# A change to a kernel

A Trainium2 kernel in raw Bass. Each change is traced through the code before it is run; then its result is given, and at the end why.

## The inputs

From the reference program:

~~~python
D_MODEL = 1024
BATCH = 1
SEQ = 128
DEPTH = 1
DEC_BATCH = 1
DEC_SEQ = 128
PAST_LEN = 128
GRID_W = 64
N_HEADS_ATT = 8
N_KV_HEADS = 2
GQA_GROUP = N_HEADS_ATT // N_KV_HEADS
DH_ATT = 64
D_ATT = N_HEADS_ATT * DH_ATT
ROPE_THETA = 10000.0
Q_BLOCK = 128
N_HEADS_M = 4
DH_M = 128
D_M = N_HEADS_M * DH_M
CHUNK = 128
D_MIX = D_ATT + D_M
N_GATE_COLS = 4 * N_HEADS_M
P_IN = D_ATT + 2 * N_KV_HEADS * DH_ATT + 4 * D_M + N_GATE_COLS
N_EXPERTS = 64
TOP_K = 8
N_GROUPS = 8
TOPK_GROUPS = 4
D_EXPERT = 256
ROUTED_SCALE = 2.5
TOKEN_BLOCK = 128
EPS = 1e-6
NEG_INIT = -1e30
kernel_name = "hybrid_mlstm_gqa_moe_diffusion_step"
_drawn_inputs = setup_inputs
def setup_inputs(seed: int = 0) -> dict:
    key = jax.random.key(seed)
    ks = jax.random.split(key, 32)
    nrm = lambda i, shape, s=1.0: jax.random.normal(ks[i], shape, jnp.float32) * s
    d = D_MODEL
    return {
        "x_prompt": nrm(0, (BATCH, SEQ, d)),
        "x_sample": nrm(1, (DEC_BATCH, DEC_SEQ, d)),
        "cache_attn_k": nrm(2, (DEC_BATCH, DEPTH, N_KV_HEADS, PAST_LEN, DH_ATT)),
        "cache_attn_v": nrm(3, (DEC_BATCH, DEPTH, N_KV_HEADS, PAST_LEN, DH_ATT)),
        "state_mlstm_c": nrm(4, (DEC_BATCH, DEPTH, 2, N_HEADS_M, DH_M, DH_M), 0.1),
        "state_mlstm_n": nrm(5, (DEC_BATCH, DEPTH, 2, N_HEADS_M, DH_M), 0.1),
        "state_mlstm_m": nrm(6, (DEC_BATCH, DEPTH, 2, N_HEADS_M), 0.5),
        "c": nrm(7, (DEC_BATCH, d)),
        "c_ctx": nrm(8, (d,)),
        "w_mod": nrm(9, (DEPTH, d, 6 * d), 0.3 * d ** -0.5),
        "b_mod": nrm(10, (DEPTH, 6 * d), 0.02),
        "norm1_w": 1.0 + nrm(11, (DEPTH, d), 0.05),
        "norm2_w": 1.0 + nrm(12, (DEPTH, d), 0.05),
        "w_in": nrm(13, (DEPTH, d, P_IN), d ** -0.5),
        "q_norm_w": 1.0 + nrm(14, (DEPTH, DH_ATT), 0.05),
        "k_norm_w": 1.0 + nrm(15, (DEPTH, DH_ATT), 0.05),
        "b_gates": nrm(16, (DEPTH, 2, 2, N_HEADS_M), 0.1) + jnp.array([0.0, 3.0], jnp.float32)[None, :, None, None],
        "m_norm_w": 1.0 + nrm(17, (DEPTH, D_M), 0.05),
        "w_out": nrm(18, (DEPTH, D_MIX, d), D_MIX ** -0.5),
        "router_w": nrm(19, (DEPTH, d, N_EXPERTS), d ** -0.5),
        "router_bias": nrm(20, (DEPTH, N_EXPERTS), 0.01),
        "w_gate": nrm(21, (DEPTH, N_EXPERTS, d, D_EXPERT), d ** -0.5),
        "w_up": nrm(22, (DEPTH, N_EXPERTS, d, D_EXPERT), d ** -0.5),
        "w_down": nrm(23, (DEPTH, N_EXPERTS, D_EXPERT, d), D_EXPERT ** -0.5),
        "ws_gate": nrm(24, (DEPTH, d, D_EXPERT), d ** -0.5),
        "ws_up": nrm(25, (DEPTH, d, D_EXPERT), d ** -0.5),
        "ws_down": nrm(26, (DEPTH, D_EXPERT, d), D_EXPERT ** -0.5),
    }
def setup_inputs(seed=0):
    import zlib
    import numpy as np
    out = dict(_drawn_inputs(seed))
    spreads = {}
    factors = {'cache_attn_k': 4.052,
     'cache_attn_v': 4.055,
     'state_mlstm_c': 5.06,
     'state_mlstm_n': 8.0,
     'state_mlstm_m': 7.33,
     'q_norm_w': 8.0,
     'm_norm_w': 8.0,
     'router_bias': 2.764}
    for name, (base, spread) in spreads.items():
        noise = np.random.default_rng([zlib.crc32(name.encode()), seed]).standard_normal(out[name].shape)
        drawn = base * np.exp(spread * noise) if base else spread * noise
        out[name] = __import__('jax').numpy.asarray(drawn.astype(out[name].dtype))
    for name, factor in factors.items():
        out[name] = (out[name] * factor).astype(out[name].dtype)
    return out
~~~

## The kernel

This version passes the check below. Parts that the changes do not touch are left out, as marked.

~~~python
from contextlib import ExitStack
import numpy as np
import concourse.bass as bass
from concourse import mybir
F32 = mybir.dt.float32
F32R = mybir.dt.float32r
I32 = mybir.dt.int32
ALU = mybir.AluOpType
ACT = mybir.ActivationFunctionType
AX = mybir.AxisListType
P = 128
NST = 2
D = 1024
# ... lines 14 to 17 left out
NE, TOPK, NG, TOPG = 64, 8, 8, 4
GE = NE // NG
FE = 256
JF = FE // P
# ... lines 22 to 33 left out
CAP = 64
SMALL = 32
N_FIXED, N_BIG = 8, 40
PAIR, QUAD = 2, 4
# ... lines 38 to 40 left out
NSLOT = 4
NTILE = 3 * NSLOT
# ... lines 43 to 48 left out
TURNS = 2
STEPS, GROUPS = 6 + 10 * TURNS, 3 + 5 * TURNS
CH = 4096
UNITS = NE // NSLOT
QUAD_UNITS = {12 // 2 * it + 2 + j for it in range(TURNS) for j in range(2)} | {UNITS - 2, UNITS - 1}
# ... lines 54 to 68 left out
PLACE, REPLACES, NTH = place_tiles()
def build(nc, t, o, overflow_at=CAP):
    ctx = ExitStack()
    with ctx:
        early = ExitStack()
        late = ExitStack()
        def sb(name, shape, dt=F32, where=ctx):
            return where.enter_context(nc.sbuf_tensor(name, shape, dt))
        def sem(name):
            return ctx.enter_context(nc.semaphore(name))
        def bc(ap, axis, shape):
            return ap.unsqueeze(axis).to_broadcast(shape)
        bank = [ctx.enter_context(nc.psum_tensor(f"bank{b}", [P, 512], F32)) for b in range(8)]
# ... lines 82 to 96 left out
        where, fills, drains, before = {}, {}, {}, {}
# ... lines 98 to 114 left out
        def evacuated(eng, name):
            eng.wait_ge(drained[where[name]], drains[name])
# ... lines 117 to 127 left out
        xt = sb("xt", [P, NST, D])
# ... lines 129 to 132 left out
        gb = sb("gb", [P, NST, D])
# ... lines 134 to 241 left out
        ptone = sb("ptone", [P, 2, NST * P], F32R, where=late)
        gslot = sb("gslot", [P, 2], where=late)
# ... lines 244 to 246 left out
        actT = sb("actT", [P, JF, 2 * CAP], where=late)
# ... lines 248 to 253 left out
        yhi = sb("yhi", [P, 2, 512], F32R, where=late)
        ylo = sb("ylo", [P, 2, 512], F32R, where=late)
# ... lines 256 to 260 left out
        outb = xn[:, :].rearrange("p (s d) -> p s d", s=NST)
# ... lines 262 to 289 left out
        kw_ready = sem("kw_ready")
# ... lines 291 to 297 stand in the diff
        sort_consts, place_ready, turns_filled, turns_copied = (
# ... lines 299 to 304 left out
        sg_filled, sg_copied = sem("sg_filled"), sem("sg_copied")
# ... lines 306 to 312 stand in the diff
        x_filled, x_copied = sem("xe_filled"), sem("xe_copied")
# ... lines 314 to 316 left out
        a_filled, a_copied = sem("a_filled"), sem("a_copied")
# ... lines 318 to 324 stand in the diff
            ins.then_inc(s, 1)
# ... lines 326 to 372 left out
        def rest_of_weights(eng, c):
            eng.wait_ge(w_upper, ORDER.index(c) + 1)
            eng.tensor_tensor(proj_rest(c), proj_weights(c), proj_upper(c).bitcast(F32),
                              ALU.subtract).then_inc(first_rest if c == 1 else w_rest, 1)
        WOUT_PARTS = [slice(0, 2), slice(2, 4), slice(4, 8)]
        def rest_of_wout(eng, part):
            eng.wait_ge(wout_upper, part + 1)
            v = WOUT_PARTS[part]
            eng.tensor_tensor(wout_lo[:, v, :], wout[:, v, :], wout_hi[:, v, :].bitcast(F32),
                              ALU.subtract).then_inc(wout_rest, 1)
# ... lines 383 to 394 left out
        down_dram = t["w_down"][0].rearrange("e (p j) n -> e p (j n)", j=JF)
        def tile_of(kind, par, part, j):
            return 4 * part + j if kind == QUAD else 6 * par + 2 * part + j
# ... lines 398 to 403 stand in the diff
        def weights_ready(pe, kind, par, part, j, unit, again):
            i = tile_of(kind, par, part, j)
            if again:
                pe.wait_ge(tile_loaded[i], unit * 16 + (PLACE.count(i) * 16 + 16))
            else:
                g = unit_of(kind, par, unit) * NTILE + i
                pe.wait_ge(tile_loaded[PLACE[g]], NTH[g] * 16)
        block = ctx.enter_context(nc.Block())
        @block.sync
        def _(sp):
            def chunk_free(i):
                if isinstance(last_use[i], str):
                    product(sp, last_use[i])
                else:
                    sp.wait_ge(chunk_used, last_use[i])
            def load_chunk(i):
                if i >= 4:
                    chunk_free(i - 4)
                for src, off, w in loads[i]:
                    kk, n = src.shape[1], src.shape[2]
                    dst = chunk(i)[:, 0:kk * w].rearrange("p (k n) -> p k n", k=kk)[:, :, off:off + n]
                    sp.dma_start(dst, src).then_inc(chunk_loaded[i % 4], 16)
            def load_wout(half, after):
                product(sp, after)
                v = slice(4 * half, 4 * half + 4)
                sp.dma_start(wout[:, v, :], t["w_out"][0].rearrange("(k p) n -> p k n", p=P)[:, v, :]).then_inc(wout_loaded[half], 16)
            sp.dma_start(ccol[:, 0, :], t["c_ctx"].rearrange("(p k) -> p k", k=KD)).then_inc(c_loaded, 16)
            sp.dma_start(ccol[:, 1, :], t["c"][0].rearrange("(p k) -> p k", k=KD)).then_inc(c_loaded, 16)
            def load_tile(g, e):
                unit, i = divmod(g, NTILE)
                part = i // 4 if unit in QUAD_UNITS else i % 6 // 2
                sp.dma_start(tile(PLACE[g]), (gate_dram, up_dram, down_dram)[part][e]).then_inc(tile_loaded[PLACE[g]], 16)
            def load_first(g):
                unit, i = divmod(g, NTILE)
# ... lines 438 to 457 left out
            sp.wait_ge(wout_half_used, 1)
            for i in (5, 6, 9, 10):
                load_first(i)
            sp.wait_ge(hm_ready, 2)
            sp.wait_ge(state_out, 16 * 6)
            load_first(2)
            product(sp, "y1b")
# ... lines 465 to 495 stand in the diff
                    released(REPLACES[g])
                    load_tile(g, experts[i % 4 if unit in QUAD_UNITS else 2 * (i // 6) + i % 2])
            def experts_of(unit):
                return [expert_at(NSLOT * unit + j) for j in range(NSLOT)]
            refill(1, range(NSLOT, 2 * NSLOT), first=len(FILL) - NTILE)
            sp.wait_ge(order_ready, 1)
            for unit in range(2, UNITS - 1):
                refill(unit, experts_of(unit))
# ... lines 504 to 530 stand in the diff
            with sp.If(cnt > overflow_at):
                refill_round(1)
                for r in range(2, ROUNDS):
# ... lines 534 to 541 stand in the diff
                then_wait(pool, "pool", pool_done, ins)
# ... lines 543 to 590 left out
            def load_max_rows(s):
                pool.dma_start(dec[s].rearrange("p (d h) q -> p d (h q)", d=2),
                               bm_dram[:, s, :, :].rearrange("d h q -> d (h q)").partition_broadcast(P)).then_inc(bm_loaded[s], 16)
# ... lines 594 to 605 stand in the diff
            pool.dma_start(gb[:, :, :], g1_dram.partition_broadcast(P)).then_inc(g1_loaded, 16)
# ... lines 607 to 610 left out
            pool.tensor_tensor(g2, g2, brow[:, 1, :], ALU.add).then_inc(g2_biased, 1)
# ... lines 612 to 618 stand in the diff
                               pattern=[[1, P]], channel_multiplier=-1).then_inc(late_consts, 1)
# ... lines 620 to 628 left out
            for it in range(TURNS):
                pool.memset(below_cap[:, 24 * it + 8:24 * it + 16], float(SMALL - CAP)).then_inc(sort_consts, 1)
# ... lines 631 to 643 left out
            for s in range(NST):
# ... lines 645 to 653 stand in the diff
            with pool.If(cnt > overflow_at):
                add_residual(1)
        @block.tensor
        def _(pe):
            mm = nc.tensor.matmul
# ... lines 659 to 938 left out
            mm(ps[0:NE, 0:1], chosen[:, 0, :].bitcast(F32), ones[:, 0:1], start=True, stop=False)
            complete("counts", mm(ps[0:NE, 0:1], chosen[:, 1, :].bitcast(F32), ones[:, 0:1], start=False, stop=True))
# ... lines 941 to 952 stand in the diff
                                 ident[0:MR, r:r + 1].to_broadcast([MR, P]), rsb[:, row, :], start=True, stop=True)
                    ins.then_inc(g2_spread, 1)
            def shared_up():
                pe.wait_ge(ws_loaded, 32)
                shared_product(bank[7], EW).then_inc(su_filled, 1)
# ... lines 958 to 983 left out
            def gather(q, group):
                if q == 0:
                    pe.wait_ge(one_ready, group + 1)
                    pe.wait_ge(posm_ready, 1)
                if q == 3:
                    pe.wait_ge(x_copied, group * 4 + 1)
# ... lines 990 to 1002 left out
            def gate_up(kind, par, n, unit, group, again, spread=False):
                w = P // kind
                opening = not again and unit == 0
                if par == 0:
                    pe.wait_ge(x_copied, group * 4 + (3 if opening else 4))
                    pe.wait_ge(t_copied, n + 1)
                for part in range(2):
                    for j in range(kind):
                        weights_ready(pe, kind, par, part, j, unit, again)
                    for k in range(KD):
                        if opening and par == 0 and part == 0 and k == 6:
                            pe.wait_ge(x_copied, group * 4 + 4)
                        for j in range(kind):
                            weights = weights_of(kind, par, part, j, unit, again).rearrange("p (k f) -> p k f", k=KD)
                            slots = slice(par * P + j * w, par * P + (j + 1) * w)
                            ins = mm(bank[6][j * w:(j + 1) * w, part * FE:(part + 1) * FE], xe[:, k, slots],
                                     weights[:, k, :], start=(k == 0), stop=(k == KD - 1))
                    ins.then_inc((gate_used, e_filled)[part], 1)
# ... lines 1021 to 1052 stand in the diff
                        pe.wait_ge(t_copied, n + 2)
                    for f in range(JF):
                        for j in range(kind):
                            weights = weights_of(kind, par, 2, j, unit, again).rearrange("p (j n) -> p j n", j=JF)
                            ins = mm(bank[4 + h][j * w:(j + 1) * w, :], actT[:, f, j * w:(j + 1) * w],
                                     weights[:, f, 512 * h:512 * h + 512], start=(f == 0), stop=(f == JF - 1))
                    ins.then_inc(y_filled, 1)
            def activations_turned(n_pair):
                pe.wait_ge(e_act, n_pair + 1)
# ... lines 1062 to 1064 left out
            def turn_slots():
# ... lines 1066 to 1072 left out
                mm(bank[3][0:1, NE:2 * NE], count_col[:, :], place[:, :], start=True, stop=True).then_inc(order_filled, 1)
# ... lines 1074 to 1078 left out
            def two_steps(kind, e, n, group, unit, following, gates=gate_s, before=True, starts=False, shared=None, ends=False,
                          again=False):
# ... lines 1081 to 1087 stand in the diff
                slots_to_tokens(kind, 1, e + kind, gates)
                if starts:
                    sort_slots()
                down(kind, 0, n, unit, group, last, again)
                if shared == "gate":
                    shared_gate()
                elif shared == "rest":
                    shared_up()
                gate_up(kind, 1, n + 1, unit, group, again, spread=ends)
# ... lines 1097 to 1103 stand in the diff
                    pe.wait_ge(sact_ready, 1)
                if not last:
                    gather(0, group + 1)
                activations_turned(n + 1)
                if ends:
                    combine(0, n, halves=(1,))
                if not last:
                    for q in range(1, 4):
                        gather(q, group + 1)
                if shared == "rest":
                    shared_down()
# ... lines 1115 to 1121 stand in the diff
                gather(2, 0)
                pe.wait_ge(gate_ready, 1)
# ... lines 1124 to 1128 left out
                for it in range(TURNS):
                    two_steps(QUAD, 24 * it + 8, 10 * it + 4, 5 * it + 2, 6 * it + 2, PAIR, shared=("gate", "rest")[it])
                    for i in range(4):
# ... lines 1132 to 1138 stand in the diff
                    gather(q, groups)
                slots_to_tokens(PAIR, 0, 0, gate_s)
                two_steps(PAIR, 0, steps, groups, units, PAIR, before=False, again=True)
# ... lines 1142 to 1158 stand in the diff
            act.dma_start(bnr[0:6 * KD, :], t["b_mod"][0].rearrange("(r q) -> r q", q=P)).then_inc(col_loaded, 16)
            act.dma_start(bnr[6 * KD:7 * KD, :], t["norm1_w"][0].rearrange("(r q) -> r q", q=P)).then_inc(col_loaded, 16)
            act.dma_start(bnr[7 * KD:8 * KD, :], t["norm2_w"][0].rearrange("(r q) -> r q", q=P)).then_inc(col_loaded, 16)
            act.dma_start(xt[:, 0, :], t["x_prompt"][0]).then_inc(x_loaded, 16)
            act.dma_start(xt[:, 1, :], t["x_sample"][0]).then_inc(x_loaded, 16)
            act.wait_ge(c_loaded, 32)
            A(cexp[:, :, :], ccol[:, :, :], ACT.Exp, scale=-1.0).then_inc(c_exp, 1)
            def token_norm():
                for s in range(NST):
                    act.wait_ge(x_loaded, 32)
                    A(xn[:, s * D:s * D + D], xt[:, s, :], ACT.Square, accum_out=ss[:, 0, s:s + 1]).then_inc(sq_ready, 1)
                act.wait_ge(ms_ready, 1)
# ... lines 1171 to 1180 stand in the diff
                act.wait_ge(x2_first, s + 1)
                act.wait_ge(x2_squared, (2, 5)[s])
                A(rstd[:, 1, s:s + 1], half_ss[:, s, 1 + s:2 + s], ACT.Sqrt, bias=first_ms[:, s:s + 1],
                  scale=1.0 / D).then_inc(x2_root, 1)
            def layer_input(s):
# ... lines 1186 to 1191 left out
                act.sem_inc(drained[where[f"x2T{s + 2}"]], 1)
            def copy_out(name, dst, cols_=slice(0, 512), src_shape=None, rows_=P, **kw_):
# ... lines 1194 to 1197 left out
                drain(name, A(dst, src, ACT.Copy, **kw_))
            def rows_out(name):
                ps = product(act, f"r{name}")
                drain(f"r{name}", A(rsb[:, MODS.index(name), :], ps[0:MR, 0:MW], ACT.Copy))
            def upper_weights(c):
# ... lines 1203 to 1205 left out
                A(proj_upper(c), proj_weights(c), ACT.Copy).then_inc(w_upper, 1)
# ... lines 1207 to 1209 left out
            def token_upper(b):
# ... lines 1211 to 1218 left out
                act.sem_inc(drained[where[f"xT{b}"]], 1)
            token_upper(0)
            act.wait_ge(chunk_loaded[proj_chunk[1] % 4], need[proj_chunk[1]])
            A(proj_upper(1)[:, 0:4, :], proj_weights(1)[:, 0:4, :], ACT.Copy).then_inc(w_upper, 1)
# ... lines 1223 to 1236 left out
            def softmax_exp(s):
# ... lines 1238 to 1250 left out
                act.wait_ge(drained[where[f"s{s}_{NH // per - 1}"]], drains[f"s{s}_{NH // per - 1}"])
                act.sem_inc(p_exp, 1)
# ... lines 1253 to 1298 left out
            def heads_transposed(s):
                ps = product(act, f"hm{s}")
                drain(f"hm{s}", A(mixed_hi[:, 4:8, s * P:s * P + P], ps[:, :].rearrange("p (a b) -> p a b", a=4), ACT.Copy))
            def upper_wout(part):
                act.wait_ge(wout_loaded[part // 2], 16)
# ... lines 1304 to 1307 left out
                A(wout_hi[:, v, :], wout[:, v, :], ACT.Copy).then_inc(wout_upper, 1)
# ... lines 1309 to 1321 left out
            for i in range(3):
                ps = product(act, f"c{i}")
                drain(f"c{i}", A(of_block(cst, i), block_of(ps, i), ACT.Copy))
# ... lines 1325 to 1348 left out
            def upper_tokens(s, a):
                ps = product(act, f"hb{s}_{a}")
                drain(f"hb{s}_{a}", A(hhi[:, s, :, 64 * a:64 * a + 64], ps[:, :].rearrange("p (q k) -> p k q", k=KD), ACT.Copy))
# ... lines 1352 to 1361 left out
            act.sem_inc(score_ready, 1)
# ... lines 1363 to 1374 left out
            def gathered(group, parts=range(4)):
                for q in parts:
# ... lines 1377 to 1383 stand in the diff
                    act.wait_ge(turns_filled, 1)
# ... lines 1385 to 1407 stand in the diff
                two_steps(2, 1)
                two_steps(4, 2, shared=True)
                with act.Fori(3, GROUPS - 1) as it:
                    two_steps(it * 2, it)
                two_steps(STEPS - 2, GROUPS - 1, last=True, ends=True)
            def later_round(r):
# ... lines 1414 to 1422 stand in the diff
                later_round(1)
# ... lines 1424 to 1430 stand in the diff
            def chain(ins):
# ... lines 1432 to 1438 left out
            def token_norm():
                dve.wait_ge(sq_ready, 2)
                V.tensor_scalar(ss[:, 0, :], ss[:, 0, :], 1.0 / D, EPS, ALU.mult, ALU.add).then_inc(ms_ready, 1)
# ... lines 1442 to 1446 left out
            def second_norm(s):
# ... lines 1448 to 1450 left out
                V.tensor_scalar(first_ms[:, s:s + 1], half_ss[:, s, 0:1], 1.0 / D, EPS, ALU.mult, ALU.add).then_inc(x2_first, 1)
# ... lines 1452 to 1456 left out
            def residual(s, n):
                if (s, n) == (0, 0):
                    dve.wait_ge(g1_loaded, 16)
# ... lines 1460 to 1465 stand in the diff
                ps = product(dve, f"r{name}")
                drain(f"r{name}", V.tensor_tensor(rsb[:, MODS.index(name), :], ps[0:MR, 0:MW], brow[:, name == "g2", :], ALU.add))
# ... lines 1468 to 1475 left out
            def mod_scale(name, i, mc, ac, ready):
                evacuated(dve, name)
                V.scalar_tensor_tensor(out=ac[:, :, :], in0=mc[:, 1, :, :], scalar=1.0,
                                       in1=bc(ncol[:, i, :], 2, [P, KD, NST]), op0=ALU.add, op1=ALU.mult).then_inc(ready, 1)
                dve.wait_ge(ready, 1)
            def layer_input(s):
                ps = product(dve, f"x2T{s}")
                for k in range(4):
                    V.tensor_scalar(hT[:, k, s * P:s * P + P], ps[:, k * P:k * P + P],
                                    acol2[:, k, s:s + 1], modc2[:, 0, k, s:s + 1], ALU.mult, ALU.add).then_inc(hT_low, 1)
                dve.wait_ge(hT_low, 4 * s + 4)
                V.sem_inc(drained[where[f"x2T{s}"]], 1)
# ... lines 1488 to 1503 left out
            V.sem_inc(x_upper[2], 1)
# ... lines 1505 to 1515 left out
            def token_rest(s):
                for b in (s, s + 2):
                    evacuated(dve, f"xT{b}")
                V.tensor_tensor(xlo[:, :, s * P:s * P + P], hT[:, :, s * P:s * P + P],
                                xhi[:, :, s * P:s * P + P].bitcast(F32), ALU.subtract).then_inc(x_rest, 1)
# ... lines 1521 to 1808 left out
            V.sem_inc(chosen_ready, 1)
# ... lines 1810 to 1844 left out
            def order_out():
                dve.wait_ge(order_filled, 1)
                V.tensor_copy(order_i[:, :], bank[3][0:1, 0:NE]).then_inc(order_ready, 1)
# ... lines 1848 to 1850 left out
                V.sem_inc(cnt_ready, 1)
            def sorted_out():
# ... lines 1853 to 1855 left out
                V.tensor_copy(gate_s[:, :, :, 0], bank[0][:, 2 * NE:4 * NE].rearrange("p (s e) -> p s e", s=NST)).then_inc(sorted_ready, 1)
                dve.wait_ge(sorted_ready, 1)
            def turned(kind, par, n):
                ps, w = bank[6 - 2 * par], P // kind
                dve.wait_ge(t_filled, n + 1)
                V.tensor_scalar(ptone[:, par, :], iota[:, :], ps[:, 1:2], None, ALU.is_equal)
# ... lines 1862 to 1868 stand in the diff
                V.tensor_copy(actT[:, :, :].rearrange("p a b -> p (a b)"), bank[6][:, 0:JF * 2 * CAP]).then_inc(a_copied, 1)
                if par == 0:
                    turned(kind, 1, n_pair + 1)
                    if starts:
# ... lines 1873 to 1891 stand in the diff
                V.tensor_tensor(sact[:, :, :], bank[7][:, :].rearrange("p (a b) -> p a b", a=JF), ssil[:, :, :],
                                ALU.mult).then_inc(sact_ready, 1)
            def first_round():
                turned(PAIR, 0, 0)
                two_steps(PAIR, 0, 0, PAIR, starts=True)
                two_steps(PAIR, 4, 2, QUAD)
                for it in range(TURNS):
# ... lines 1899 to 1905 stand in the diff
                if r == 1:
                    chain(V.tensor_tensor(posm_s[:, :, :], posm_s[:, :, :], bc(below_cap[:, :], 2, [P, NE, NST]), ALU.subtract))
                chain(V.tensor_scalar(posm_s[:, :, :], posm_s[:, :, :], -float(CAP), None, ALU.add))
                dve.wait_ge(t_filled, steps)
# ... lines 1910 to 1939 stand in the diff
def rope_table():
# ... lines 1941 to 1965 left out
~~~

## The check

Each version is built for the chip and then run in the instruction-level simulator with its race detector on. The run must end, and the outputs must be finite and agree with the reference within bounds. A version can fail by a data race, a semaphore race, a deadlock, NaN or inf, wrong values, a read of memory that it has not written, or a refusal by the build. The simulator fills memory that was never written with NaN and refuses most reads of bytes that still belong to an earlier tile.

## Change 1, to the kernel above

~~~diff
--- before.py
+++ after.py
@@ -291,7 +291,7 @@
         mw_loaded, state_out = sem("mw_loaded"), sem("state_out")
         h_ms, h_sd, o_sig, hm_ready = sem("h_ms"), sem("h_sd"), sem("o_sig"), sem("hm_ready")
         x1_ready = sem("x1_ready")
-        x1_quarter = sem("x1_quarter")
+        x1_quarter, x1_pool = sem("x1_quarter"), sem("x1_pool")
         score_ready, chosen_ready, posm_ready, cnt_ready = (
             sem("score_ready"), sem("chosen_ready"), sem("posm_ready"), sem("cnt_ready"))
         token_ids = sem("token_ids")
@@ -306,7 +306,7 @@
         dve_done, pool_done = sem("dve_done"), sem("pool_done")
         out_done = sem("out_done")
         tile_loaded = [sem(f"tile_loaded{i}") for i in range(NTILE + 4)]
-        last_columns = sem("last_columns")
+        last_columns = [sem(f"last_columns{i}") for i in range(2)]
         first_stream = sem("first_stream")
         g2_spread, g2_kept = sem("g2_spread"), sem("g2_kept")
         one_ready = sem("one_ready")
@@ -318,7 +318,7 @@
         y_filled, y_hi, y_lo = sem("y_filled"), sem("y_hi"), sem("y_lo")
         gate_ready, su_filled = sem("gate_ready"), sem("su_filled")
         c_used, all_done, scaled = sem("c_used"), sem("all_done"), sem("scaled")
-        final_ready = [[sem(f"final_ready{i}_{s}") for s in range(NST)] for i in range(2)]
+        final_ready = [sem(f"final_ready{s}") for s in range(NST)]
         seen = {"dve": 0, "pool": 0}
         def then_wait(eng, key, s, ins):
             seen[key] += 1
@@ -398,6 +398,17 @@
         def unit_of(kind, par, unit):
             return unit + par if kind == QUAD else unit
         FIRST_BANKS = (7, 0, 3, 4)
+        G2_BANKS = ((7, 4), (4, 5))
+        FINAL = (slice(512, 1024), slice(256, 512), slice(0, 256))
+        FINAL_BANK = (5, 4, 7)
+        N_FINAL = len(FINAL)
+        def final_out(i):
+            return bank[FINAL_BANK[i]][:, FINAL[i].start % 512:FINAL[i].start % 512 + FINAL[i].stop - FINAL[i].start]
+        def final_y(y, i):
+            return y[:, :, :].rearrange("p n c -> p (n c)")[:, FINAL[i]]
+        def final_acc(s, i):
+            n = FINAL[i].start // 512
+            return bank[2 * s + n][:, FINAL[i].start - 512 * n:FINAL[i].stop - 512 * n]
         def weights_of(kind, par, part, j, unit, again):
             i = tile_of(kind, par, part, j)
             return tile(i if again else PLACE[unit_of(kind, par, unit) * NTILE + i])
@@ -465,31 +476,32 @@
             for i in (7, 8, 11):
                 load_first(i)
             load_first(NTILE + 3)
-            sp.wait_ge(x1_ready, 4)
+            sp.wait_ge(x1_ready, 3)
+            sp.wait_ge(x1_pool, 1)
             load_first(NTILE + 2)
             product(sp, "x2T3")
             load_first(NTILE)
             sp.dma_start(ws[:, 2 * EW:3 * EW], t["ws_down"][0].rearrange("(p j) n -> p (j n)", j=JF)).then_inc(ws_loaded, 16)
             def expert_at(position):
                 return sp.value_load(order_i[0:1, bass.ds(position, 1)], min_val=0, max_val=NE - 1)
-            def after(step, part):
+            def after(step, part, more=0):
                 if part == 0:
                     sp.wait_ge(gate_used, step + 1)
                 elif part == 1:
                     sp.wait_ge(e_filled, step + 1)
                 else:
-                    sp.wait_ge(y_filled, step * 2 + 2)
+                    sp.wait_ge(y_filled, step * 2 + 2 + more)
             def released(g):
                 unit, i = divmod(g, NTILE)
                 if unit in QUAD_UNITS:
                     after(FIRST_STEP[unit], i // 4)
                 else:
                     after(FIRST_STEP[unit] + i // 6, i % 6 // 2)
-            def load_columns(g, e, h):
-                w = slice(512 * h, 512 * h + 512)
+            def load_columns(g, e, i):
+                w = FINAL[i]
                 ins = sp.dma_start(tile(PLACE[g]).rearrange("p (j n) -> p j n", j=JF)[:, :, w],
                                    down_dram[e].rearrange("p (j n) -> p j n", j=JF)[:, :, w])
-                ins.then_inc(last_columns if h == 1 else tile_loaded[PLACE[g]], 16)
+                ins.then_inc(last_columns[i] if i < 2 else tile_loaded[PLACE[g]], 16)
             def refill(unit, experts, first=0, end=NTILE):
                 for i in range(first, end):
                     g = unit * NTILE + i
@@ -504,27 +516,26 @@
             experts = experts_of(UNITS - 1)
             refill(UNITS - 1, experts, end=8)
             released(REPLACES[UNITS * NTILE - 1])
-            for h in (1, 0):
+            for i in range(N_FINAL):
                 for j in range(NSLOT):
-                    load_columns(UNITS * NTILE - NSLOT + j, experts[j], h)
+                    load_columns(UNITS * NTILE - NSLOT + j, experts[j], i)
             def refill_again(experts, n):
                 for i in range(NTILE):
                     if i % 2 == 0 and n is not None:
-                        after(n + i // 6, i % 6 // 2)
+                        after(n + i // 6, i % 6 // 2, more=1)
                     sp.dma_start(tile(i), (gate_dram, up_dram, down_dram)[i % 6 // 2][experts[2 * (i // 6) + i % 2]]).then_inc(
                         tile_loaded[i], 16)
             def refill_round(r):
                 before = STEPS - 2 + (r - 1) * (NE // 2)
                 if r == 1:
-                    after(STEPS - 1, 2)
+                    after(STEPS - 1, 2, more=1)
                     refill_again(experts_of(0), None)
                 with sp.Fori(1 if r == 1 else 0, UNITS) as g:
                     refill_again([expert_at(g * NSLOT + j) for j in range(NSLOT)], g * 2 + before)
             def store_outputs(turn):
-                for n, s in ((1, 1), (1, 0), (0, 1), (0, 0)):
-                    w = slice(512 * n, 512 * n + 512)
-                    sp.wait_ge(final_ready[1 - n][s], turn + 1)
-                    sp.dma_start(o["y_sample" if s else "y_prompt"][0][:, w], outb[:, s, w]).then_inc(out_done, 16)
+                for i, s in ((0, 1), (1, 1), (0, 0), (1, 0)) + (((2, 1),) if turn else ()) + ((2, 0),):
+                    sp.wait_ge(final_ready[s], N_FINAL * turn + i + 1)
+                    sp.dma_start(o["y_sample" if s else "y_prompt"][0][:, FINAL[i]], outb[:, s, FINAL[i]]).then_inc(out_done, 16)
             sp.wait_ge(cnt_ready, 1)
             cnt = sp.value_load(cint[0:1, 0:1], min_val=0, max_val=NST * P + CAP)
             store_outputs(0)
@@ -534,8 +545,8 @@
                     with sp.If(cnt > r * overflow_at):
                         refill_round(r)
                 store_outputs(1)
-                sp.wait_ge(out_done, 128)
-            sp.wait_ge(out_done, 64)
+                sp.wait_ge(out_done, 2 * 32 * N_FINAL)
+            sp.wait_ge(out_done, 32 * N_FINAL)
         @block.gpsimd
         def _(pool):
             def chain(ins):
@@ -594,12 +605,12 @@
             pool.wait_ge(x_rest, 2)
             pool.wait_ge(bm_stored, 32)
             load_max_rows(0)
-            load_max_rows(1)
             evacuated(pool, "rg1")
             for c in range(CT):
                 pool.dma_start(g1_dram[:, MW * c:MW * c + MW],
                                rsb[P // CT * c:P // CT * c + NST, MODS.index("g1"), :]).then_inc(g1_stored, 16)
             product(pool, "s1_3")
+            load_max_rows(1)
             pool.dma_start(mw[:, :], t["m_norm_w"][0].partition_broadcast(P)).then_inc(mw_loaded, 16)
             pool.wait_ge(g1_stored, 64)
             product(pool, "pv1")
@@ -612,7 +623,10 @@
             pool.dma_start(o["new_mlstm_c"][0, 0].rearrange("a h d e -> d (a h) e"), cst[:, :, 0:DM]).then_inc(state_out, 16)
             evacuated(pool, "nT")
             pool.dma_start(o["new_mlstm_n"][0, 0].rearrange("a h d -> (a h) d"), nst[:, :]).then_inc(state_out, 16)
-            pool.wait_ge(x1_ready, 4)
+            evacuated(pool, "y1_0")
+            pool.tensor_tensor(xt[:, 1, 0:512], xt[:, 1, 0:512], gb[:, 1, 0:512], ALU.add).then_inc(x1_pool, 1)
+            pool.wait_ge(x1_ready, 3)
+            pool.wait_ge(x1_quarter, 1)
             pool.wait_ge(state_out, 16 * 6)
             pool.memset(ones_r[:, :].bitcast(F32), 1.0).then_inc(late_consts, 1)
             pool.affine_select(out=up_to_tok[:, :], in_=ones[:, :], compare_op=ALU.is_ge, fill=0.0, base=0,
@@ -645,9 +659,9 @@
                 pool.iota(gate[:, s, :, 1], [[0, NE]], base=s * P + 1, channel_multiplier=1, **exact).then_inc(token_ids, 1)
                 pool.iota(gate_s[:, s, :, 1], [[0, NE]], base=s * P + 1, channel_multiplier=1, **exact).then_inc(token_ids, 1)
             def add_residual(turn):
-                w = slice(512, 1024)
-                pool.wait_ge(scaled, 4 * turn + 1)
-                pool.tensor_tensor(outb[:, 1, w], outb[:, 1, w], xt[:, 1, w], ALU.add).then_inc(final_ready[0][1], 1)
+                for i, w in enumerate(FINAL):
+                    pool.wait_ge(scaled, 2 * N_FINAL * turn + 2 * i + 1)
+                    pool.tensor_tensor(outb[:, 1, w], outb[:, 1, w], xt[:, 1, w], ALU.add).then_inc(final_ready[1], 1)
             pool.wait_ge(cnt_ready, 1)
             cnt = pool.value_load(cint[0:1, 0:1], min_val=0, max_val=NST * P + CAP)
             add_residual(0)
@@ -941,12 +955,12 @@
             acc = [[bank[0], bank[1]], [bank[2], bank[3]]]
             def shared_gate():
                 shared_product(bank[7], 0, (1,)).then_inc(sg_filled, 1)
-            def spread_g2():
+            def spread_g2(n):
                 row = MODS.index("g2")
-                for q, (s, n) in enumerate(((0, 0), (0, 1), (1, 0), (1, 1))):
-                    if q == 3:
+                for s in range(NST):
+                    ps = bank[G2_BANKS[n][s]]
+                    if (n, s) == (0, 1):
                         pe.wait_ge(g2_kept, 1)
-                    ps = bank[(7, 4, 5, 7)[q]]
                     for c in (2 * n, 2 * n + 1):
                         r = P // CT * c + s
                         ins = mm(ps[:, MW * (c - 2 * n):MW * (c - 2 * n + 1)],
@@ -1021,32 +1035,55 @@
                     if spread and part == 0:
                         pe.wait_ge(g2_biased, 1)
                         pe.wait_ge(y_lo, n * 2)
-                        spread_g2()
-            def combine(par, n_pair, first=False, final=False, halves=(0, 1)):
+                        spread_g2(1)
+                        spread_g2(0)
+            def combine(par, n_pair, first=False, halves=(0, 1), more=0):
                 for i in halves:
                     n = 1 - i
-                    pe.wait_ge(y_hi, n_pair * 2 + (i + 1))
-                    pe.wait_ge(y_lo, n_pair * 2 + (i + 1))
+                    pe.wait_ge(y_hi, n_pair * 2 + (i + 1) + more)
+                    pe.wait_ge(y_lo, n_pair * 2 + (i + 1) + more)
                     for s in range(NST):
                         for y in (yhi, ylo):
                             ins = mm(acc[s][n][:, :], ptone[:, par, s * P:s * P + P], y[:, n, :],
                                      start=(first and y is yhi), stop=False, skip_group_check=True)
-                    if final:
-                        ins.then_inc(all_done, 1)
-                    elif i == 1:
+                    if i == 1:
                         ins.then_inc(c_used, 1)
-            def down(kind, par, n, unit, group, last, again, ends=False):
+            def combine_final(i):
+                if i == 2:
+                    pe.wait_ge(scaled, 2 * i)
+                for y, ready in ((yhi, y_hi), (ylo, y_lo)):
+                    pe.wait_ge(ready, (STEPS - 1) * 2 + (i + 1))
+                    for s in range(NST):
+                        ins = mm(final_acc(s, i), ptone[:, 1, s * P:s * P + P], final_y(y, i),
+                                 start=False, stop=False, skip_group_check=True)
+                ins.then_inc(all_done, 1)
+            def down_final(unit):
+                w = P // QUAD
+                pe.wait_ge(a_copied, STEPS)
+                pe.wait_ge(g2_kept, 2 * NST)
+                for i, cols_ in enumerate(FINAL):
+                    if i < 2:
+                        pe.wait_ge(last_columns[i], 16 * NSLOT)
+                    else:
+                        for j in range(QUAD):
+                            weights_ready(pe, QUAD, 1, 2, j, unit, False)
+                    for f in range(JF):
+                        for j in range(QUAD):
+                            weights = weights_of(QUAD, 1, 2, j, unit, False).rearrange("p (j n) -> p j n", j=JF)
+                            ins = mm(final_out(i)[j * w:(j + 1) * w, :], actT[:, f, j * w:(j + 1) * w],
+                                     weights[:, f, cols_], start=(f == 0), stop=(f == JF - 1))
+                    ins.then_inc(y_filled, 1)
+                    if i == 1:
+                        combine_final(0)
+                        combine_final(1)
+                combine_final(2)
+            def down(kind, par, n, unit, group, last, again):
                 w = P // kind
                 for i, h in enumerate((1, 0)):
-                    if ends and i == 0:
-                        pe.wait_ge(last_columns, 16 * NSLOT)
-                    if i == (1 if ends else 0):
+                    if i == 0:
                         for j in range(kind):
                             weights_ready(pe, kind, par, 2, j, unit, again)
-                    if i == 0:
                         pe.wait_ge(a_copied, n + 1)
-                        if ends:
-                            pe.wait_ge(g2_kept, 3)
                         if par == 1 and not last:
                             pe.wait_ge(x_copied, group * 4 + 7)
                     elif par == 0:
@@ -1081,7 +1118,7 @@
                 last = following is None
                 gate_up(kind, 0, n, unit, group, again)
                 if before:
-                    combine(1, n - 1)
+                    combine(1, n - 1, more=int(again))
                 if starts:
                     turn_slots()
                 activations_turned(n)
@@ -1097,7 +1134,7 @@
                 if starts:
                     pe.wait_ge(sorted_ready, 1)
                     pe.wait_ge(cnt_ready, 1)
-                combine(0, n, starts, halves=(0,) if ends else (0, 1))
+                combine(0, n, starts, halves=(0,) if ends else (0, 1), more=int(again))
                 if shared == "gate":
                     pe.wait_ge(sg_copied, 1)
                 elif shared == "rest":
@@ -1115,7 +1152,10 @@
                 pe.wait_ge(a_copied, n + 2)
                 if not last:
                     slots_to_tokens(following, 0, e + 2 * kind, gate_s)
-                down(kind, 1, n + 1, unit, group, last, again, ends)
+                if ends:
+                    down_final(unit)
+                else:
+                    down(kind, 1, n + 1, unit, group, last, again)
             def first_round():
                 gather_first()
                 evacuated(pe, "counts")
@@ -1132,7 +1172,6 @@
                         two_steps(PAIR, 24 * it + 16 + 4 * i, 10 * it + 6 + 2 * i, 5 * it + 3 + i, 6 * it + 4 + i,
                                   PAIR if i < 3 else QUAD)
                 two_steps(QUAD, NE - 8, STEPS - 2, GROUPS - 1, NE // 4 - 2, None, ends=True)
-                combine(1, STEPS - 1, final=True)
             def later_round(r):
                 steps, groups, units = STEPS + (r - 1) * (NE // 2), GROUPS + (r - 1) * (NE // 4), (r - 1) * UNITS
                 for q in range(4):
@@ -1142,17 +1181,17 @@
                 with pe.Fori(1, NE // 4 - 1) as it:
                     two_steps(PAIR, it * 4, it * 2 + steps, it + groups, it + units, PAIR, again=True)
                 two_steps(PAIR, NE - 4, steps + NE // 2 - 2, groups + NE // 4 - 1, units + UNITS - 1, None, again=True)
-                combine(1, steps + NE // 2 - 1)
+                combine(1, steps + NE // 2 - 1, more=1)
                 pe.wait_ge(c_used, steps + NE // 2 - 1)
             first_round()
             cnt = pe.value_load(cint[0:1, 0:1], min_val=0, max_val=NST * P + CAP)
             with pe.If(cnt > overflow_at):
-                pe.wait_ge(scaled, 4)
+                pe.wait_ge(scaled, 2 * N_FINAL)
                 later_round(1)
                 for r in range(2, ROUNDS):
                     with pe.If(cnt > r * overflow_at):
                         later_round(r)
-                pe.sem_inc(all_done, 2)
+                pe.sem_inc(all_done, N_FINAL)
         @block.scalar
         def _(act):
             A = nc.scalar.activation
@@ -1171,10 +1210,10 @@
                 A(rstd[:, 0, :], ss[:, 0, :], ACT.Sqrt).then_inc(sd_ready, 1)
             def second_norm(s):
                 for n in range(2 + s):
-                    if (s, n) == (1, 1):
-                        act.wait_ge(x1_quarter, 1)
+                    if s == 1:
+                        act.wait_ge((x1_pool, x1_quarter, x1_ready)[n], (1, 1, 3)[n])
                     else:
-                        act.wait_ge(x1_ready, n + 1 if s == 0 else (3, None, 4)[n])
+                        act.wait_ge(x1_ready, n + 1)
                     w = ((slice(0, 512), slice(512, 1024)), (slice(0, 512), slice(512, 768), slice(768, 1024)))[s][n]
                     A(xnv[:, s, :, :].rearrange("p k q -> p (k q)")[:, w], xt[:, s, w], ACT.Square,
                       accum_out=half_ss[:, s, n:n + 1]).then_inc(x2_squared, 1)
@@ -1377,7 +1416,7 @@
                     act.wait_ge(x_filled, group * 4 + (q + 1))
                     A(xe[:, 2 * q:2 * q + 2, :], bank[(7, 4, 5, 7)[q]][:, :].rearrange("p (a b) -> p a b", a=2),
                       ACT.Copy).then_inc(x_copied, 1)
-            def pair(par, n_pair, group, last=False, starts=False):
+            def pair(par, n_pair, group, last=False, starts=False, ends=False, more=0):
                 act.wait_ge(e_filled, n_pair + 1)
                 A(sil[:, :], bank[6][:, 0:FE], ACT.Silu).then_inc(e_silu, 1)
                 if starts:
@@ -1385,23 +1424,29 @@
                     A(slots_turned[:, :, :].rearrange("p a b -> p (a b)"), bank[1][0:NE, :], ACT.Copy).then_inc(turns_copied, 1)
                 if par == 1 and not last:
                     gathered(group + 1)
+                if ends:
+                    for i in range(N_FINAL):
+                        act.wait_ge(y_filled, n_pair * 2 + (i + 1))
+                        A(final_y(yhi, i), final_out(i), ACT.Copy, scale=gslot[:, par:par + 1]).then_inc(y_hi, 1)
+                    return
                 for i, n in enumerate((1, 0)):
-                    act.wait_ge(y_filled, n_pair * 2 + (i + 1))
+                    act.wait_ge(y_filled, n_pair * 2 + (i + 1) + more)
                     A(yhi[:, n, :], bank[4 + n][:, :], ACT.Copy, scale=gslot[:, par:par + 1]).then_inc(y_hi, 1)
             def shared_gate():
                 act.wait_ge(sg_filled, 1)
                 A(ssil[:, 1, :], bank[7][:, NST * P:2 * NST * P], ACT.Silu).then_inc(sg_copied, 1)
-            def keep_g2():
-                for q in range(4):
-                    act.wait_ge(g2_spread, q + 1)
-                    A(gb[:, q // 2, 512 * (q % 2):512 * (q % 2) + 512], bank[(7, 4, 5, 7)[q]][:, :], ACT.Copy).then_inc(g2_kept, 1)
-            def two_steps(n, group, last=False, shared=False, starts=False, ends=False):
-                pair(0, n, group, last, starts)
+            def keep_g2(n, first):
+                for s in range(NST):
+                    act.wait_ge(g2_spread, first + s + 1)
+                    A(gb[:, s, 512 * n:512 * n + 512], bank[G2_BANKS[n][s]][:, :], ACT.Copy).then_inc(g2_kept, 1)
+            def two_steps(n, group, last=False, shared=False, starts=False, ends=False, more=0):
+                pair(0, n, group, last, starts, more=more)
                 if shared:
                     shared_gate()
                 if ends:
-                    keep_g2()
-                pair(1, n + 1, group, last)
+                    keep_g2(1, 0)
+                    keep_g2(0, NST)
+                pair(1, n + 1, group, last, ends=ends, more=more)
             def first_round():
                 gathered_first()
                 two_steps(0, 0, starts=True)
@@ -1414,9 +1459,11 @@
                 steps, groups = STEPS + (r - 1) * (NE // 2), GROUPS + (r - 1) * (NE // 4)
                 gathered(groups)
                 with act.Fori(0, NE // 4 - 1) as it:
-                    two_steps(it * 2 + steps, it + groups)
-                two_steps(steps + NE // 2 - 2, groups + NE // 4 - 1, last=True)
+                    two_steps(it * 2 + steps, it + groups, more=1)
+                two_steps(steps + NE // 2 - 2, groups + NE // 4 - 1, last=True, more=1)
             first_round()
+            act.wait_ge(final_ready[1], N_FINAL)
+            act.dma_start(o["y_sample"][0][:, FINAL[2]], outb[:, 1, FINAL[2]]).then_inc(out_done, 16)
             act.wait_ge(cnt_ready, 1)
             cnt = act.value_load(cint[0:1, 0:1], min_val=0, max_val=NST * P + CAP)
             with act.If(cnt > overflow_at):
@@ -1424,7 +1471,7 @@
                 for r in range(2, ROUNDS):
                     with act.If(cnt > r * overflow_at):
                         later_round(r)
-                act.wait_ge(y_hi, 2 * STEPS + NE)
+                act.wait_ge(y_hi, 2 * STEPS + NE + 1)
         @block.vector
         def _(dve):
             V = nc.vector
@@ -1460,6 +1507,8 @@
                 ps = product(dve, f"y{s}_{n}")
                 w = slice(512 * n, 512 * n + 512)
                 drain(f"y{s}_{n}", V.tensor_tensor(gb[:, s, w], ps[:, :], gb[:, s, w], ALU.mult))
+                if (s, n) == (1, 0):
+                    return
                 evacuated(dve, f"y{s}_{n}")
                 V.tensor_tensor(xt[:, s, w], xt[:, s, w], gb[:, s, w], ALU.add).then_inc(x1_ready, 1)
             def gate_rows_out(name):
@@ -1862,7 +1911,7 @@
                 for j in range(kind):
                     ins = V.tensor_copy(gslot[j * w:(j + 1) * w, par:par + 1], ps[j * w:(j + 1) * w, 2 * j:2 * j + 1])
                 ins.then_inc(t_copied, 1)
-            def pair(kind, par, e, n_pair, following, starts=False):
+            def pair(kind, par, e, n_pair, following, starts=False, ends=False, more=0):
                 dve.wait_ge(e_silu, n_pair + 1)
                 V.tensor_tensor(act_e[:, :], bank[6][:, FE:2 * FE], sil[:, :], ALU.mult).then_inc(e_act, 1)
                 dve.wait_ge(a_filled, n_pair + 1)
@@ -1873,19 +1922,36 @@
                         order_out()
                 elif following is not None:
                     turned(following, 0, n_pair + 1)
+                if ends:
+                    finish_all(par, n_pair)
+                    return
                 for i, n in enumerate((1, 0)):
-                    dve.wait_ge(y_hi, n_pair * 2 + (i + 1))
+                    dve.wait_ge(y_hi, n_pair * 2 + (i + 1) + more)
                     V.scalar_tensor_tensor(out=ylo[:, n, :], in0=bank[4 + n][:, :], scalar=gslot[:, par:par + 1],
                                            in1=yhi[:, n, :].bitcast(F32), op0=ALU.mult, op1=ALU.subtract).then_inc(y_lo, 1)
                 if par == 0 and following is not None:
                     if starts:
                         sorted_out()
                     one_hots(following, e + 2 * kind, posm_s)
-            def two_steps(kind, e, n, following, starts=False, shared=False):
-                pair(kind, 0, e, n, following, starts)
+            def finish_all(par, n_pair):
+                def rest(i):
+                    dve.wait_ge(y_hi, n_pair * 2 + (i + 1))
+                    V.scalar_tensor_tensor(out=final_y(ylo, i), in0=final_out(i), scalar=gslot[:, par:par + 1],
+                                           in1=final_y(yhi, i).bitcast(F32), op0=ALU.mult, op1=ALU.subtract).then_inc(y_lo, 1)
+                rest(0)
+                rest(1)
+                scale(0, 0)
+                scale(0, 1)
+                rest(2)
+                residual_out(0, 0)
+                scale(0, 2)
+                residual_out(0, 1)
+                residual_out(0, 2)
+            def two_steps(kind, e, n, following, starts=False, shared=False, ends=False, more=0):
+                pair(kind, 0, e, n, following, starts, more=more)
                 if shared:
                     shared_act()
-                pair(kind, 1, e, n + 1, following)
+                pair(kind, 1, e, n + 1, following, ends=ends, more=more)
             def shared_act():
                 dve.wait_ge(su_filled, 1)
                 dve.wait_ge(sg_copied, 1)
@@ -1899,7 +1965,7 @@
                     two_steps(QUAD, 24 * it + 8, 10 * it + 4, PAIR, shared=(it == 1))
                     for i in range(4):
                         two_steps(PAIR, 24 * it + 16 + 4 * i, 10 * it + 6 + 2 * i, PAIR if i < 3 else QUAD)
-                two_steps(QUAD, NE - 8, STEPS - 2, None)
+                two_steps(QUAD, NE - 8, STEPS - 2, None, ends=True)
             def later_round(r):
                 steps, groups = STEPS + (r - 1) * (NE // 2), GROUPS + (r - 1) * (NE // 4)
                 dve.wait_ge(one_ready, groups)
@@ -1910,30 +1976,27 @@
                 one_hots(PAIR, 0, posm_s)
                 turned(PAIR, 0, steps)
                 with dve.Fori(0, NE // 4 - 1) as it:
-                    two_steps(PAIR, it * 4, it * 2 + steps, PAIR)
-                two_steps(PAIR, NE - 4, steps + NE // 2 - 2, None)
-            halves = [slice(512, 1024), slice(0, 512)]
-            def finish(turn, i):
-                w = halves[i]
-                dve.wait_ge(g2_kept, 4)
-                dve.wait_ge(all_done, 2 * turn + i + 1)
+                    two_steps(PAIR, it * 4, it * 2 + steps, PAIR, more=1)
+                two_steps(PAIR, NE - 4, steps + NE // 2 - 2, None, more=1)
+            def scale(turn, i):
+                dve.wait_ge(g2_kept, 2 * NST)
+                dve.wait_ge(all_done, N_FINAL * turn + i + 1)
                 for s in (1, 0):
-                    V.tensor_tensor(outb[:, s, w], bank[2 * s + 1 - i][:, :], gb[:, s, w], ALU.mult).then_inc(scaled, 1)
-                for s in ((0,) if i == 0 else (1, 0)):
-                    dve.wait_ge(scaled, 4 * turn + 2 * i + 2 - s)
-                    V.tensor_tensor(outb[:, s, w], outb[:, s, w], xt[:, s, w], ALU.add).then_inc(final_ready[i][s], 1)
+                    V.tensor_tensor(outb[:, s, FINAL[i]], final_acc(s, i), gb[:, s, FINAL[i]], ALU.mult).then_inc(scaled, 1)
+            def residual_out(turn, i):
+                dve.wait_ge(scaled, 2 * N_FINAL * turn + 2 * i + 2)
+                V.tensor_tensor(outb[:, 0, FINAL[i]], outb[:, 0, FINAL[i]], xt[:, 0, FINAL[i]], ALU.add).then_inc(final_ready[0], 1)
             first_round()
-            for i in range(2):
-                finish(0, i)
             cnt = dve.value_load(cint[0:1, 0:1], min_val=0, max_val=NST * P + CAP)
             with dve.If(cnt > overflow_at):
                 later_round(1)
                 for r in range(2, ROUNDS):
                     with dve.If(cnt > r * overflow_at):
                         later_round(r)
-                dve.wait_ge(out_done, 64)
-                for i in range(2):
-                    finish(1, i)
+                dve.wait_ge(out_done, 32 * N_FINAL)
+                for i in range(N_FINAL):
+                    scale(1, i)
+                    residual_out(1, i)
 _OUTS = [("y_prompt", (1, P, D)), ("y_sample", (1, P, D)), ("new_attn_k", (1, 1, NKV, P, DH)),
          ("new_attn_v", (1, 1, NKV, P, DH)), ("new_mlstm_c", (1, 1, 2, NM, DM, DM)),
          ("new_mlstm_n", (1, 1, 2, NM, DM)), ("new_mlstm_m", (1, 1, 2, NM))]
~~~

### Trace

1. Hunks in order.
- `x1_pool` added; `last_columns` becomes two semaphores; `final_ready` one per stream.
- New `G2_BANKS`, `FINAL` (512:1024, 256:512, 0:256), `FINAL_BANK` (5, 4, 7), views `final_out`, `final_y`, `final_acc`.
- SP: x1 waits split; `after(more)`; three column loads per expert; stores per piece; `out_done` 96/192.
- Pool: `load_max_rows(1)` moved later; Pool adds `xt[:,1,0:512]`; `add_residual` over three pieces.
- PE: `spread_g2(n)`; `combine(more)`; new `combine_final`, `down_final`; `scaled` 6, `all_done` +3.
- ACT: `second_norm` waits; `pair(ends, more)`; `keep_g2(n, first)`; one store of `y_sample[:, 0:256]`.
- DVE: `residual(1,0)` returns early; `finish_all`, `scale`, `residual_out` replace `finish`.

2. Views. STEPS = 26, GROUPS = 13. `final_out(0)` = bank5[0:512], `final_out(1)` = bank4[256:512], `final_out(2)` = bank7[0:256]. `final_acc(s,0)` = bank 2s+1, full; `final_acc(s,1)` = bank 2s [256:512]; `final_acc(s,2)` = bank 2s [0:256]. `final_y(y,0)` = `y[:,1,:]`; pieces 1 and 2 split `y[:,0,:]`. Widths 512, 256, 256 agree on both sides of every operation.

3. x1 counts. Before: `x1_ready` reached 4; the old wait for (1,0) was 3. With (1,0) returning early, (0,0)=1, (0,1)=2 and the last quarter gives 3. The source of that last increment and of `x1_quarter` is left out. ACT waits `x1_pool` 1, `x1_quarter` 1, `x1_ready` 3 for its three slices, matching the writers. Pool's add follows `evacuated(pool, "y1_0")`, the drain attached to the DVE multiply into `gb[:,1,0:512]`; operands are SBUF only, legal on GpSimd. SP's `x1_ready` 3 plus `x1_pool` 1 covers the old condition. Pool drops the wait for (1,0), which is its own instruction; its next writes are `ones_r` and `up_to_tok`, whose aliasing is left out. Other readers of `xt[:,1,0:512]` and the reader of `dec[1]` are also left out. The moved load sits behind `product(pool, "s1_3")`; whether that product depends on `bm_loaded[1]` is not printed.

4. g2 spreading. Order on PE: `spread_g2(1)` writes bank4 (s=0), bank5 (s=1); `spread_g2(0)` writes bank7 (s=0), then bank4 (s=1) after `pe.wait_ge(g2_kept, 1)`. ACT: `keep_g2(1,0)` waits `g2_spread` 1, 2 and reads banks 4, 5; `keep_g2(0,2)` waits 3, 4 and reads 7, 4. `g2_kept` 1 is the read of bank4, so the rewrite is ordered. Do banks 4 and 5 still hold step 24's output? n = 25, `y_lo >= 50` covers both halves. Rows: n selects c = 2n, 2n+1 and the copy lands in `gb[:, s, 512n:]`, as before. `down_final` waits `g2_kept` 4 before writing 5, 4, 7.

5. Does ACT's write of `gb[:,1,0:512]` race Pool's new read? Pool read → `x1_pool` → ACT wait in `second_norm(1)`, earlier on the same ACT stream than `keep_g2`. Closed.

6. Weights. `last_columns[0]` and `[1]` each receive four DMAs, 64, and PE waits 64, the full total. Piece 2 increments `tile_loaded` once per tile, as h=0 did; `weights_ready` holds. Column sets are disjoint.

7. Counts in the last step. Before it `y_filled`, `y_hi`, `y_lo` = 50. PE increments 51, 52, 53. ACT waits 51, 52, 53; DVE `rest(i)` waits `y_hi` 51, 52, 53; `combine_final(i)` waits 50+i+1. Each is single-producer. The totals end at 53, so `more=1` shifts later rounds: first `combine(1, n-1)` there is skipped by `before=False`; ACT's end wait is 52+64+1 = 117 = 53+64 for one round.

8. Deadlock? PE: down0, down1, cf0, cf1, down2, cf2 (needs `scaled` 4). DVE: rest0, rest1, scale0 (`all_done` 1), scale1 (`all_done` 2), rest2 (`y_hi` 53), residual_out0, scale2 (`all_done` 3). down2 needs nothing from DVE; `scaled` 4 comes after scale1, which needs cf1 only; `y_lo` 53 comes from rest2 before scale2. No cycle. Pool waits `scaled` 1, 3, 5: the s=1 multiplies. ACT waits `final_ready[1]` 3 then stores.

9. Bank conflicts. The Trainium skill, page "PSUM — Partial Sum Buffer", states that two engines on one bank and quadrant collide even at disjoint columns. scale1 reads banks 2, 0 at [256:512]; cf2 writes [0:256] of the same banks, behind `pe.wait_ge(scaled, 2 * i)` = 4. Closed. scale0 reads banks 3, 1; cf1 writes 0, 2. scale2 follows `all_done` 3. ACT reads bank4 while DVE reads bank5, then ACT bank7; DVE on each bank follows `y_hi`. down2 writes bank7, last read under `g2_kept`. `all_done` rides the last matmul; the page "TensorE: Matmul & The Clock Gate" states matmuls end in program order.

10. Overwrite of `yhi`, `ylo`. ACT's piece 0 writes `yhi[:,1,:]`, read by `combine(0, 24, halves=(0,))`; pieces 1, 2 write `yhi[:,0,:]`, read by `halves=(1,)`. Both precede `down_final` on PE, whose `y_filled` ACT waits; DVE follows through `y_hi`. Piece 2 and cf1's read of 256:512: disjoint bytes.

11. Written bits. Down pieces start with `start=True` per quadrant j, on banks 5, 4, 7, one group per quadrant. `acc` banks 0 to 3 get only `start=False` on columns already written, so they accumulate.

12. Output side. `residual_out(0,i)` waits `scaled` 2, 4, 6, covering its same-engine read. `out_done` in turn 0: SP stores (0,1), (1,1), (0,0), (1,0), (2,0) = 80, ACT 16, total 96 = 32·3. Turn 1: six, 192. Can the wait at 96 be met by turn 1 increments? Those follow DVE's own wait at 96. SP waits `final_ready[s]` i+1, single producer each. Pool's read of `xt[:,1,0:512]` follows its own earlier write, ordered through `x1_pool`, ACT, PE and `scaled`. DVE no longer reads `xt[:,1]` at the end.

13. Overflow path. PE's `gather` rewrites banks 7, 4, 5 after `scaled` 6, which follows rest2. `refill_round(1)` waits `y_filled` 53, after all down weights are read. In `refill_again`, `more=1` applies to part 2 only; g=0, r=2 uses later steps, shifted by one as needed. For r=1, g=1: n = 2+24 = 26, wait 55 = 53+2. In the first later step ACT overwrites `yhi` after `y_filled` 54, behind cf2. `all_done` +3 gives 4, 5, 6 for `scale(1,i)`, after `c_used`. `c_used` counts are unchanged, since the old final combine did not increment it.

14. Removed waits: `g2_kept` 3 became 4; `x_copied` was skipped for `last`; `t_copied` applies to par 0. `ptone[:,1]` for step 25 is covered by `a_copied` and `y_lo`, DVE increments after `turned`; the last instruction there carries `t_copied` in DVE order. Nothing lost.

15. Weighing. No printed line gives a fault. The residual risk is in unprinted consumers of `x1_ready` and `dec[1]`. The riskiest new access is cf2's write to banks 0 and 2 beside scale1's read, closed by `pe.wait_ge(scaled, 2 * i)`. The forecast is a pass.

Verdict before the run: it passes the check (chance of passing: 66 in 100).

### Result

The version passed the check. It also gave the right result on a Trainium2 chip.

## Why change 1 passed

A near version failed with a data race:

~~~text
PsumBankConflict: PSUM bank conflict (core 0): PE WRITE(bank0) and the earlier DVE READ(bank0) both use PSUM bank 0, partitions 0-31, and nothing orders them: the earlier instruction is DVE instruction #469 and engine PE is only synchronized with DVE instructions through #465.
Prior Instruction I-9489 : DVE TensorTensor out=[dt.float32@xn_set+256:[[2048, 128], [1, 256]]] in=[dt.float32@bank0_set+256:[[512, 128], [1, 256]], dt.float32@gb_set+256:[[2048, 128], [1, 256]]] op=AluOpType.mult  update:S[scaled]++1
[cut]
~~~

From that version to this one:

~~~diff
--- before.py
+++ after.py
@@ -1050,4 +1050,6 @@
                         ins.then_inc(c_used, 1)
             def combine_final(i):
+                if i == 2:
+                    pe.wait_ge(scaled, 2 * i)
                 for y, ready in ((yhi, y_hi), (ylo, y_lo)):
                     pe.wait_ge(ready, (STEPS - 1) * 2 + (i + 1))
~~~

The fragile place is the split of one accumulator bank into two output pieces. `final_acc(s, 1)` is bank `2 * s`, columns 256:512, and `final_acc(s, 2)` is the same bank, columns 0:256. `scale(0, 1)` reads the first on DVE; `combine_final(2)` writes the second on PE.

The Trainium skill, page "PSUM — Partial Sum Buffer", states the deciding rule: two engines on one bank and quadrant collide even at disjoint columns, and colliding reads mostly return wrong data.

DVE runs `rest(0)`, `rest(1)`, `scale(0, 0)`, `scale(0, 1)`, `rest(2)`. `scaled` reaches 2, then 3 (bank 2, s=1), then 4 (bank 0, s=0). `pe.wait_ge(scaled, 2 * i)` at i = 2 waits for 4, the completion of both reads, before the first matmul of the piece.

The near version lacks that wait. Its message names the earlier instruction: a DVE multiply reading `bank0_set+256` with `gb_set+256`, 256 wide, incrementing `scaled`, which is the s=0 multiply of `scale(0, 1)`. The PE write is likely the `yhi` matmul of `combine_final(2)` at s=0. It waits only for `y_hi` 53 from ACT; the `y_lo` 53 wait, which follows `rest(2)`, comes only before the `ylo` matmuls. The near version on a chip: not run. The version with the wait gave the right result on a chip.

The trace in hindsight. The forecast was right. Step 9 decided it, naming the banks 0 and 2 pair and the wait for `scaled` 4; the near version's message confirms that pair's read.

Step 3 holds in "Pool drops the wait for (1,0)": the old count of 4 on `x1_ready` included the (1,0) add, which now runs on Pool and increments `x1_pool`, and Pool does not wait on `x1_pool`. The step leaves out that Pool gains a wait for `x1_quarter` 1.

Step 3 rested partly on left-out lines: the quarter increments, the readers of `dec[1]`, and the aliasing of `ones_r` and `up_to_tok`. The pass settles those doubts for the checked inputs. Whether the overflow path of steps 7, 12 and 13 ran is not shown.

To carry over. When a change splits a PSUM accumulator into column pieces inside one bank, and another engine reads an earlier piece without waiting for the later one to be written, check that the first matmul into the later piece is ordered after that read, as by a wait for its completion count. A wait placed before a later matmul of the same group does not cover the first one.
